# A change to a kernel

A Trainium2 kernel in raw Bass. Each change is traced through the code before it is run; then its result is given, and at the end why.

## The inputs

From the reference program:

~~~python
D_MODEL = 1024
BATCH = 1
SEQ = 256
DEPTH = 1
SSD_D_INNER = 1024
SSD_HEAD_DIM = 64
SSD_HEADS = SSD_D_INNER // SSD_HEAD_DIM
SSD_GROUPS = 2
SSD_STATE = 128
SSD_CONV = 4
SSD_CHUNK = 128
SSD_CONV_DIM = SSD_D_INNER + 2 * SSD_GROUPS * SSD_STATE
ATTN_HEAD_DIM = 128
ATTN_HEADS_PER_GROUP = 4
DILATED_GROUPS = ((128, 1), (512, 4), (2048, 16))
ATTN_HEADS = ATTN_HEADS_PER_GROUP * len(DILATED_GROUPS)
ATTN_WIDTH = ATTN_HEADS * ATTN_HEAD_DIM
ATTN_OUT_WIDTH = ATTN_HEADS_PER_GROUP * ATTN_HEAD_DIM
POOL_WINDOWS = (2, 4, 8, 16)
POOL_WIDTH = 1024
POOL_GROUP_WIDTH = POOL_WIDTH // len(POOL_WINDOWS)
N_BRANCHES = 3
D_FF = 4 * D_MODEL
EPS = 1e-6
IN_SIZES = (SSD_D_INNER, SSD_CONV_DIM, SSD_HEADS, ATTN_WIDTH, ATTN_WIDTH, ATTN_WIDTH, POOL_WIDTH, N_BRANCHES * D_MODEL)
IN_WIDTH = SSD_D_INNER + SSD_CONV_DIM + SSD_HEADS + 3 * ATTN_WIDTH + POOL_WIDTH + N_BRANCHES * D_MODEL
DEPTH_2 = 2
HEAD_DIM = 64
A_Q_HEADS = 8
A_KV_HEADS = 2
WINDOW = 128
N_BUCKETS = 32
def setup_inputs(seed=0):
    out = dict(first_inputs(seed))
    for name, value in second_inputs(seed + 1).items():
        if name != "x":
            out[name + "_2"] = value
    return out
def setup_inputs(seed=0):
    import zlib
    import numpy as np
    out = dict(_drawn_inputs(seed))
    spreads = {}
    factors = {'conv_b': 8.0,
     'd_skip': 6.009,
     'ssd_norm_w': 3.493,
     'q_norm_w': 7.292,
     'k_norm_w': 6.938,
     'pool_scale': 3.257,
     'rel_bias_2': 3.86,
     'norm_mix_w_2': 5.2,
     'norm_ffn_w_2': 6.277,
     'final_norm_w_2': 25.036,
     'attn_sinks_2': 48.611,
     'dn_norm_w_2': 8.0,
     'lru_conv_b_2': 39.894,
     'lru_gate_a_b_2': 200.0,
     'lru_gate_x_b_2': 64.0,
     'moe_router_b_2': 28.536}
    for name, (base, spread) in spreads.items():
        noise = np.random.default_rng([zlib.crc32(name.encode()), seed]).standard_normal(out[name].shape)
        drawn = base * np.exp(spread * noise) if base else spread * noise
        out[name] = jnp.asarray(drawn.astype(out[name].dtype))
    for name, factor in factors.items():
        out[name] = (out[name] * factor).astype(out[name].dtype)
    return out
~~~

## The kernel

This version passes the check below. Parts that the changes do not touch are left out, as marked.

~~~python
import math
from contextlib import ExitStack
import numpy as np
import concourse.bass as bass
from concourse import mybir
P = 128
F32 = mybir.dt.float32
F32R = mybir.dt.float32r
ACT = mybir.ActivationFunctionType
ALU = mybir.AluOpType
AX = mybir.AxisListType
D = 1024
S = 256
KT = D // P
TT = S // P
NEG = -1.0e30
# ... lines 17 to 23 left out
EXPERTS = 8
ROUNDS = TT * EXPERTS
# ... lines 26 to 35 left out
def constant_columns():
# ... lines 37 to 39 left out
    parts = {
# ... lines 41 to 47 left out
        "causal_neg": np.where(k <= m, 0.0, NEG),
        "causal64_neg": np.where((k <= m) & block, 0.0, NEG),
        "eps": np.full((P, 1), EPS),
# ... lines 51 to 56 stand in the diff
        if w == 1:
            parts["level1"] = -1.0 * (same & (m % 2 == 1) & (k % 2 == 0))
        else:
            parts[f"level{w}"] = same & (k % (2 * w) >= w) & (m % (2 * w) < w)
    for g, w in enumerate(POOL_WINDOWS):
        lag = m - k
        parts[f"pool_first{g}"] = ((lag >= 0) & (lag < w)) / np.minimum(m + 1.0, w) - (lag == 0)
# ... lines 64 to 106 left out
LATER_STAGES = ("ff1", "ff2", "ffn", "ffn_down", "cd_xy", "cd_y", "cd_sc", "cd_out")
# ... lines 108 to 110 left out
class Plan:
# ... lines 112 to 117 left out
    def add(self, name, chunks):
        self.stage[name] = (len(self.chunks), self.steps)
        for pieces, kt, n, steps in chunks:
            self.steps += steps
            per = PART // n
            first = len(self.parts)
            if name in SPLIT_STAGES:
                self.parts += [(len(self.chunks), k, min(k + per, kt)) for k in range(0, kt, per)]
            self.parts_of.append(range(first, len(self.parts)))
            self.chunks.append((pieces, kt, n, self.steps))
# ... lines 128 to 142 left out
    def down(name, a, rows, steps=1):
# ... lines 144 to 177 left out
    both = []
# ... lines 179 to 202 left out
    def __call__(self, ins, sem=None):
        sem = sem or self.step
# ... lines 205 to 207 left out
    def settle(self):
        self.eng.wait_ge(*self.last)
# ... lines 210 to 214 left out
SRAW, SX, SZ, SXC, SXX, SXD, SB, SST, SCB = 4096, 7296, 10368, 12416, 14464, 16512, 17536, 17792, 18816
SE, SMASK = 6144, 19416
FH, FT, FP = 2048, 13312, 15360
XN, EG, EH, ES, ESEL, ELAST, EROW, EY, MO, FROW = 10240, 12288, 13312, 14336, 15360, 15616, 15872, 16128, 17152, 18176
EROWS = (9216, 11264)
GATE1, GATE2, GATE_LAST, LAST_AT, LAST_TMP = 400, 402, 404, 406, 408
# ... lines 221 to 230 left out
LOUT, LRAW, LX, LY, LB, LR, LI, LA = 0, 3072, 5248, 7296, 9344, 12416, 14464, 16512
# ... lines 232 to 242 left out
UNITS = 6
HALVES = 2 * RING + 1
SLAB = 3072
SLAB_PART = SLAB // 2
SUMS_AT = {2: 5, 4: 1}
def build(nc, w, consts_dram, const_at, out, scratch):
    with ExitStack() as ctx:
        def sb(name, *shape):
            return ctx.enter_context(nc.sbuf_tensor(name, [P, *shape], F32))
        sems = {}
        def sem(name):
            if name not in sems:
                sems[name] = ctx.enter_context(nc.semaphore(name))
            return sems[name]
# ... lines 257 to 260 left out
        gain = sb("gain", D)
        shift = sb("shift", 2, 2 * KT)
# ... lines 263 to 265 left out
        router = sb("router", KT, EXPERTS)
        small = sb("small", 640)
        rounds = ctx.enter_context(nc.sbuf_tensor("rounds", [P, 3 + 2 * TT], mybir.dt.int32))
        slot_of = sb("slot_of", TT, ROUNDS + 1)
        h_low = ctx.enter_context(nc.sbuf_tensor("h_low", [P, KT, S], F32R))
        with ExitStack() as early:
            part_high = early.enter_context(nc.sbuf_tensor("part_high", [P, HIGHS, PART], F32R))
            slab, ada, arena_t, ring, hT = (
                early.enter_context(nc.sbuf_tensor(name, [P, *shape], F32))
# ... lines 275 to 277 left out
        with ExitStack() as rounded:
            _, arena_split, ring_low, h_high = (
                rounded.enter_context(nc.sbuf_tensor(name, [P, *shape], F32R))
# ... lines 281 to 286 left out
        def split_sb(name, *shape):
            return ctx.enter_context(nc.sbuf_tensor(name, [P, *shape], F32R))
        HALF = SLOT // 2
        w_high, w_low = split_sb("w_high", 3, HALF), split_sb("w_low", 2, HALF)
        tokens_hl = split_sb("tokens_hl", 2, KT, P)
# ... lines 292 to 294 left out
        ps = ctx.enter_context(nc.psum_tensor("ps", [P, 8, 512], F32))
        A = alloc_views(arena_t)
        slab_a = A(SLAB_AT, 3, 2 * D)
        slab_b = slab[:].rearrange("p a n -> p (a n)").rearrange("p (a n) -> p a n", n=D)
        TABLES = {"pool": ("pool_first0", "dist00", POOL_AT), "dist": ("dist00", "bucket_line", DIST_AT)}
        def con(name):
            o, n = const_at[name]
            return consts[:, o:o + n]
        def table(name):
            first, _, at = TABLES[name[:4]]
# ... lines 305 to 317 left out
        ident, ones = con("ident"), con("ones")
        plan = make_plan(w)
        slopes = alibi_slopes(HEADS)
        SPREAD = {"dt_bias": (0, 16), "a_log": (16, 16), "d_skip": (32, 16), "attn_sinks_2": (48, 8),
                  "dn_a_log_2": (56, 8), "dn_dt_bias_2": (64, 8), "moe_router_b_2": (72, 8)}
        def spr(name):
            o, n = SPREAD[name]
            return spread[:, o:o + n]
        ssd_ident16, ssd_causal16 = (arena_t[:, SMASK + 64 * i:SMASK + 64 * i + 64].bitcast(mybir.dt.bfloat16)
                                     for i in range(2))
# ... lines 328 to 338 stand in the diff
        def cd_tile(x_, k):
            return cd_tiles(x_, k, k + 1)
# ... lines 341 to 346 left out
        lin_done = sem("lin_done")
# ... lines 348 to 352 left out
        def lin0(name):
            return plan.stage[name][1]
# ... lines 355 to 375 left out
        def _(sp):
# ... lines 377 to 389 left out
            for i, (pieces, kt, n, _) in enumerate(plan.chunks):
# ... lines 391 to 403 left out
                for name, stage in (("dist", "v"), ("pool", "pool_mix")):
                    if i == plan.stage[stage][0]:
                        first, end, at = TABLES[name]
# ... lines 407 to 412 left out
                if i == plan.stage["qkv_b"][0]:
                    skew = bass.AP(tensor=scratch.tensor, offset=127, ap=[[8 * 384 - 1, P], [384, 8], [1, 256]])
                    sp.wait_ge(lin_done, lin0("ff2") + 8)
                    sp.dma_start(A(T5_OFF, 8, 256), skew).then_inc(sem("bias_in"), 16)
                for off, src in pieces:
                    m = src.shape[1] * src.shape[2]
                    dst = ring[:, i % RING, off:off + m].rearrange("p (k n) -> p k n", n=src.shape[2])
                    sp.dma_start(dst, src).then_inc(w_landed[i % RING], 16)
# ... lines 421 to 430 left out
            def expert_weights(before, e, from_half=0):
                for m in range(from_half, E_STEPS):
                    sp.wait_ge(sem("low_ready"), e * E_STEPS + (before * E_STEPS + m - HALVES + 1))
                    expert_half(e, m)
            for m in range(2 * RING):
                if m % 2 == 0:
                    sp.wait_ge(lin_done, plan.chunks[len(plan.chunks) - RING + m // 2][3])
                expert_half(0, m)
            sp.wait_ge(sem("routed"), 1)
            expert_half(0, 2 * RING)
# ... lines 441 to 447 stand in the diff
                    expert_weights(EXPERTS, e)
            sp.end_ifs()
            for t in range(TT):
                for h in range(2):
                    sl = slice(h * 512, (h + 1) * 512)
                    sp.wait_ge(sem("x_final"), 2 * TT + 2 * t + h + 1)
                    sp.dma_start(out[0, t * P:(t + 1) * P, sl], A(EROWS[t], D)[:, sl]).then_inc(out_written, 16)
            sp.wait_ge(out_written, 16 * 2 * TT)
# ... lines 456 to 465 left out
        def _(pool):
            first = ada_w[0].rearrange("(p k) n -> p k n", p=P)
# ... lines 468 to 483 left out
            for u in range(1, UNITS):
                pool.wait_ge(sem("mod_summed"), 2 * u + 1)
# ... lines 486 to 491 left out
                for j in range(2 * KT):
# ... lines 493 to 495 left out
                    rows = ada_w[u // 2].rearrange("(p k) n -> p k n", p=P)[:, j // 2, c:c + SLAB_PART]
                    pool.dma_start(slab[:, j % 2, :], rows).then_inc(sem(f"slab_full{j % 2}"), 16)
                if u == 3:
# ... lines 499 to 503 left out
                    pool.wait_ge(sem("operand_ready"), OPERAND_READY["beta_decay"])
# ... lines 505 to 507 left out
                    for t in range(TT):
                        pool.wait_ge(sem("kv_copied"), 2 + t + 1)
                        nc.gpsimd.tensor_tensor(by_head(kdec[:, t, :]), by_head(kbg[:, t, :]), per_token(SEG + 16, t), ALU.mult
                                                ).then_inc(sem("kv_scaled"), 1)
# ... lines 512 to 524 stand in the diff
            G = nc.gpsimd
            def two(c):
                return small[:, c:c + 2]
            top = two(568), two(570)
            gate = two(GATE1), two(GATE2)
# ... lines 530 to 537 left out
            for j in range(2):
                L(G.tensor_copy(rounds[:, 2 + TT * j:2 + TT * j + TT], top[j]))
                L(G.tensor_scalar(in_last[j], back[j], 0.5, None, ALU.is_ge))
# ... lines 541 to 544 left out
            L(G.tensor_tensor(two(LAST_AT), back[0], back[1], ALU.add))
            L.settle()
# ... lines 547 to 553 stand in the diff
            for j in range(2):
                L(G.tensor_tensor(gate[j], gate[j], in_last[j], ALU.subtract))
            L(G.tensor_tensor(two(GATE_LAST), in_last[0], in_last[1], ALU.add))
            pool.wait_ge(sem("pool_moved"), 16)
            pool.dma_start(A(EROW, TT * P), last_slots.rearrange("(a n) -> a n", a=1).broadcast_to([P, TT * P])
# ... lines 559 to 586 left out
        def _(pe):
# ... lines 588 to 592 left out
            def h_ready(u, t, k):
                pe.wait_ge(sem("h_odd" if k % 2 else "h_even"), (u - 1) * KT + 4 * t + k // 2 + 1)
# ... lines 595 to 699 left out
                                pe.wait_ge(sem("mod_taken"), unit + 2)
# ... lines 701 to 713 left out
                            mm.then_inc(sem("down_out"), 1)
# ... lines 715 to 726 left out
                mm.then_inc(sem("mod_summed"), 1)
# ... lines 728 to 732 left out
                mm.then_inc(sem("mod_summed"), 1)
# ... lines 734 to 738 left out
                mm.then_inc(sem("mod_summed"), 1)
# ... lines 740 to 743 left out
                mm.then_inc(sem("mod_summed"), 1)
            def turn_token(u, t):
                src = A(XN_OF[u], TT, D)
                pe.wait_ge(sem("x_scaled"), TT * u + t + 1)
                for k in range(KT):
                    mm = pe.transpose(ps[:, 4 * t + k % 2, (k // 2) * P:(k // 2 + 1) * P], src[:, t, k * P:(k + 1) * P],
                                      ident)
                mm.then_inc(sem("h_turned"), 1)
            def stay_awake(bank, n):
                for _ in range(n):
                    pe.matmul(ps[:, bank, :], ident, consts[:, 0:512], start=True, stop=True)
            def turn_first(t):
                pe.wait_ge(sem("x_scaled"), t + 1)
                for k in range(KT):
                    mm = pe.transpose(first_turned(t, k), A(XN_OF[0], TT, D)[:, t, k * P:(k + 1) * P], ident)
                mm.then_inc(sem("h_turned"), 1)
# ... lines 760 to 763 left out
                    pe.wait_ge(sem("mod_taken"), u + 2)
# ... lines 765 to 772 left out
            pe.wait_ge(sem("operand_ready"), OPERAND_READY["line_lhs"])
# ... lines 774 to 914 left out
            pe.wait_ge(sem("operand_ready"), OPERAND_READY["dtA"])
            pe.matmul(ps[:, 5, 0:32], con("until"), small[:, 32:64], start=True, stop=True)
            pe.matmul(ps[:, 5, 32:48], con("after"), dtA[:, 0, :], start=True, stop=True).then_inc(sem("product_done"), 1)
# ... lines 918 to 942 left out
                pe.wait_ge(sem("operand_ready"), OPERAND_READY[f"y_normed{t}"])
# ... lines 944 to 946 left out
                mm.then_inc(sem("product_done"), 1)
# ... lines 948 to 956 left out
            mm.then_inc(sem("product_done"), 1)
# ... lines 958 to 965 left out
            mm.then_inc(sem("product_done"), 1)
            token_part("z", 0, 3, z0)
            pe.wait_ge(sem("operand_ready"), OPERAND_READY["xs_taken"])
            token_part("z", 1, 0, z1)
            pe.wait_ge(sem("operand_ready"), OPERAND_READY["ssd_inputs"])
# ... lines 971 to 974 left out
            mm.then_inc(sem("product_done"), 1)
# ... lines 976 to 982 left out
            mm.then_inc(sem("product_done"), 1)
# ... lines 984 to 993 left out
                        pe.wait_ge(sem("operand_ready"), OPERAND_READY["yoff_out"])
# ... lines 995 to 1006 left out
                pe.wait_ge(sem("operand_ready"), OPERAND_READY[f"mix_done{t}"])
# ... lines 1008 to 1010 left out
                mm.then_inc(sem("product_done"), 1)
# ... lines 1012 to 1025 left out
                    pe.wait_ge(sem("gain_out"), 1)
# ... lines 1027 to 1045 left out
            pe.wait_ge(sem("gain_out"), 2)
# ... lines 1047 to 1114 left out
            pe.wait_ge(sem("operand_ready"), OPERAND_READY["dn_g"])
# ... lines 1116 to 1138 left out
                mm.then_inc(sem("product_done"), 1)
# ... lines 1140 to 1179 left out
            pe.wait_ge(sem("operand_ready"), OPERAND_READY["kb"])
# ... lines 1181 to 1309 left out
                        mm.then_inc(sem("down_out"), 1)
# ... lines 1311 to 1317 left out
                        pe.wait_ge(sem("gain_out"), 3)
# ... lines 1319 to 1323 left out
            def lru_product(at, g0):
                wt = A(at, KT, P)
                pe.wait_ge(sem("tables_in"), 64)
                for g in range(g0, g0 + 4):
                    if g >= 4:
                        pe.wait_ge(sem("lru_gate"), 2 * (g - 3))
                    else:
                        pe.wait_ge(sem("vector2"), 1 + g // 2)
# ... lines 1332 to 1335 left out
                    mm.then_inc(sem("product_done"), 1)
            for c in range(7):
# ... lines 1338 to 1343 left out
                if c == 1:
                    pe.wait_ge(sem("gain_out"), 4)
                name, first = (("cd_xy", 0), ("cd_y", 3), ("cd_sc", 4))[(c >= 3) + (c >= 4)]
                feature_chunk(name, c - first, 2 * (c % 2) if c else 6, first_of=None if c else 4)
# ... lines 1348 to 1366 stand in the diff
            pe.matmul(ps[:, 1, 8:16], con("until"), mask[:, 1, :], start=False, stop=True).then_inc(sem("routed"), 1)
            pe.matmul(ps[:, 7, 0:8], ones, mask[:, 0, :], start=True, stop=False)
            pe.matmul(ps[:, 7, 0:8], ones, mask[:, 1, :], start=False, stop=True).then_inc(sem("routed"), 1)
            xn, hidden = A(XN, TT, D), A(EH, 2, 512)
# ... lines 1371 to 1383 left out
            def number_tokens():
                for t in range(TT):
                    mm = pe.matmul(ps[:, 4, 0:1], select[:, t, :], con("token_number")[:, t:t + 1], start=(t == 0),
                                   stop=(t == TT - 1))
                mm.then_inc(sem("routed"), 1)
            def turn_fetched():
                for k in range(KT):
# ... lines 1391 to 1398 stand in the diff
                def last_product(m, acts, k0):
                    high, low = (a.rearrange("p (k n) -> p k n", n=D) for a in half_of(m)[1:])
                    pe.wait_ge(sem("high_ready"), i * E_STEPS + (m + 1))
                    for h in range(2):
                        sl = slice(h * 512, (h + 1) * 512)
# ... lines 1404 to 1436 left out
                                pe.wait_ge(sem("tokens_low"), i * 2 + (half + 1))
# ... lines 1438 to 1456 left out
            pe.wait_ge(sem("tokens_low"), n_rounds * 2 + 2)
# ... lines 1458 to 1461 left out
                              start=True, stop=True).then_inc(sem("product_done"), 1)
        @block.scalar
        def _(act):
            L = Lane(act, sem("act_step"))
            eps = con("eps")
            def f(o, i, fn, s=None, **kw):
                L(nc.scalar.activation(o, i, fn, **kw), s)
            def copy(o, i, s=None):
                L(nc.scalar.copy(o, i), s)
# ... lines 1471 to 1476 left out
            def root_table():
                f(small[:, 630:631], eps, ACT.Sqrt)
            def half_squares(u, t, h):
                sl = slice(h * 512, (h + 1) * 512)
                ss, root = small[:, 626 + t:627 + t], small[:, 632 + t:633 + t]
                f(A(XN_OF[u], TT, D)[:, t, sl], x[:, t, sl], ACT.Square, accum_out=ss)
                L.settle()
                if h == 0:
                    f(root, ss, ACT.Identity, bias=eps, scale=1.0 / D)
                else:
                    f(root, ss, ACT.Sqrt, sem("norm_root"), bias=root, scale=1.0 / D)
                L.settle()
            def turned_odd(u, t, tiles=range(1, KT, 2)):
                dst = A(H_OF[u], KT, S) if u in H_OF else hT
                act.wait_ge(sem("h_turned"), TT * u + t + 1)
                for k in tiles:
                    f(dst[:, k, t * P:(t + 1) * P], ps[:, 4 * t + k % 2, (k // 2) * P:(k // 2 + 1) * P], ACT.Identity,
                      sem("h_odd"), scale=shift[:, u % 2, k:k + 1],
# ... lines 1495 to 1498 left out
            def norm_stage(u):
                root_table()
                act.wait_ge(sem("mod_taken"), u + 2)
                for t in range(TT):
                    for h in range(2):
                        if u not in H_OF and (t, h) == (1, 1):
                            turned_odd(u, 0)
                        act.wait_ge(sem("x_added"), 4 * (u - 1) + 2 * t + h + 1)
                        half_squares(u, t, h)
                if u in H_OF:
                    order = ((0, 1), (0, 3), (1, 1), 0, (1, 3), 1, (0, 5), (1, 5), 2, (0, 7), (1, 7), 3)
                    turned = 0
                    for step in order:
                        if step in range(4):
                            act.wait_ge(sem("h_odd"), (u - 1) * KT + turned)
                            act.wait_ge(sem("h_even"), (u - 1) * KT + 4 + step + 1)
                            h_high(u, step)
                        else:
                            turned_odd(u, step[0], step[1:])
                            turned += 1
                else:
                    turned_odd(u, 1)
                act.wait_ge(sem("mod_summed"), 2 * u + 3)
                copy(gain[:], ps[:, 2:4, :].rearrange("p a n -> p (a n)"), sem("gain_out"))
# ... lines 1523 to 1546 left out
                act.wait_ge(sem("mod_taken"), (r + 1) // 2)
# ... lines 1548 to 1570 left out
            act.wait_ge(sem("h_turned"), 2)
# ... lines 1572 to 1685 left out
            act.wait_ge(sem("product_done"), PRODUCT_DONE["acum_mm"])
# ... lines 1687 to 1710 left out
            act.wait_ge(sem("product_done"), PRODUCT_DONE["cb_mm"])
# ... lines 1712 to 1717 left out
            act.wait_ge(sem("product_done"), PRODUCT_DONE["state_mm"])
# ... lines 1719 to 1767 left out
                act.wait_ge(sem("product_done"), PRODUCT_DONE[f"y_turned{t}"])
# ... lines 1769 to 1780 left out
                act.wait_ge(sem("product_done"), PRODUCT_DONE[f"mix_turned{t}"])
# ... lines 1782 to 1834 left out
            def raw_copy(g):
                act.wait_ge(lin_done, lin0("qkv_b") + g + 1)
                copy(pair(raw, g)[:, :, 3:259], ps[:, g % 2, :].rearrange("p (a b) -> p a b", a=2), sem("ab_out1"))
# ... lines 1838 to 1887 left out
            act.wait_ge(sem("product_done"), PRODUCT_DONE["dn_gc"])
# ... lines 1889 to 1913 left out
            act.wait_ge(sem("product_done"), PRODUCT_DONE["dn_gcb"])
# ... lines 1915 to 1938 left out
            for ci in range(4):
# ... lines 1940 to 1944 left out
                if ci % 2:
                    L.settle()
                    f(A(DSQ + 512 * t, 512), o_[:, t, :], ACT.Square, sem("dn_osq"))
                    act.wait_ge(sem("operand_ready"), OPERAND_READY[f"dn_oss{t}"])
                    f(small[:, 448 + 8 * t:456 + 8 * t], small[:, 432 + 8 * t:440 + 8 * t], ACT.Sqrt, sem("act_params"),
                      bias=eps, scale=1.0 / 64)
# ... lines 1951 to 1981 left out
            def lru_sigmoid(name, ns):
                for n in ns:
                    act.wait_ge(sem("product_done"), PRODUCT_DONE[f"{name}{n // 2}"])
                    f(A(LR if name == "lru_a" else LI, KT, S)[:, n, :],
                      ps[:, 4 + n // 2, (n % 2) * S:(n % 2 + 1) * S], ACT.Sigmoid, sem("lru_gate"),
                      bias=col("lru_gate_a_b_2" if name == "lru_a" else "lru_gate_x_b_2", n))
# ... lines 1988 to 1990 left out
            for c in range(7):
# ... lines 1992 to 1994 left out
                if c == 4:
                    L.settle()
                    for n in range(KT):
                        f(A(LA, KT, S)[:, n, :], A(LR, KT, S)[:, n, :], ACT.Exp, sem("scalar2") if n == KT - 1 else None,
                          scale=small[:, 408 + n:409 + n])
# ... lines 2000 to 2009 left out
                    act.wait_ge(sem("vector2"), 3)
# ... lines 2011 to 2018 left out
                for j in range(2):
# ... lines 2020 to 2022 left out
                    if g < 4:
# ... lines 2024 to 2027 left out
                        for n in (2 * g, 2 * g + 1):
                            f(A(LX, KT, S)[:, n, :], raw[:, n, 0:S], ACT.Identity, sem("cd_out1") if n % 2 else None,
                              scale=col("lru_conv_w_2", n), bias=col("lru_conv_b_2", n))
# ... lines 2031 to 2038 left out
            cd_high(4, A(LH + 1536, 512), 6)
            feed(cd_out + 1)
# ... lines 2041 to 2052 stand in the diff
            def modulated(n, k):
                act.wait_ge(sem("gathered"), n)
                nc.scalar.activation(A(EG, KT, P)[:, k, :], ps[:, 0, k * P:(k + 1) * P], ACT.Identity,
                                     scale=shift[:, 1, k:k + 1], bias=shift[:, 1, KT + k:KT + k + 1])
# ... lines 2057 to 2067 stand in the diff
                    p = half_at(m)
                    landed = (16 * uses[p // 2] if half_landed[p] is w_landed[min(p // 2, RING - 1)] else 0)
                    act.wait_ge(half_landed[p], i * (16 * ROUND_USES) + (landed + 16 * (m // HALVES + 1)))
# ... lines 2071 to 2100 left out
                        f(root, ss, ACT.Sqrt, sem("norm_root"), bias=root, scale=1.0 / D)
                    L.settle()
        @block.vector
        def _(dve):
            L = Lane(dve, sem("dve_step"))
            V = nc.vector
            def tt(o, a, b, op, s=None):
                L(V.tensor_tensor(o, a, b, op), s)
            def ts(o, a, c1, op, c2=None, op2=None, s=None):
                if op2 is None:
                    L(V.tensor_scalar(o, a, c1, None, op), s)
                else:
                    L(V.tensor_scalar(o, a, c1, c2, op, op2), s)
            def stt(o, a, c, b, op, op2, s=None):
                L(V.scalar_tensor_tensor(out=o, in0=a, scalar=c, in1=b, op0=op, op1=op2), s)
            def copy(o, i, s=None):
                L(V.tensor_copy(o, i), s)
            def first_take(h):
                dve.wait_ge(sem("cols_out"), len(row_n))
                dve.wait_ge(sem("mod_summed"), h + 1)
                four, more = slice(4 * h, 4 * h + 4), KT + 4 * h
# ... lines 2122 to 2139 left out
                dve.wait_ge(sem("h_turned"), TT)
# ... lines 2141 to 2160 left out
                   A(REL_AT, 8)[0:33, :].unsqueeze(2).broadcast_to([33, 8, P]), ALU.mult, sem("operand_ready"))
# ... lines 2162 to 2205 left out
                dve.wait_ge(sem("mod_summed"), 2 * u + 2)
# ... lines 2207 to 2211 left out
                copy(shift[:, u % 2, KT:2 * KT], sums[:, 0:KT], sem("mod_taken"))
            def norm_rstd(u, t):
                dve.wait_ge(sem("norm_root"), TT * u + t + 1)
# ... lines 2215 to 2217 left out
                ts(A(XN_OF[u], TT, D)[:, t, :], x[:, t, :], small[:, 602 + t:603 + t], ALU.mult, s=sem("x_scaled"))
            def turned_even(u, t, tiles=range(0, KT, 2)):
                dst = A(H_OF[u], KT, S) if u in H_OF else hT
                dve.wait_ge(sem("h_turned"), TT * u + t + 1)
# ... lines 2222 to 2225 left out
                       s=sem("h_even"))
# ... lines 2227 to 2243 left out
            def residual(u, tmp, last, chunk=None, parts=()):
                def add(t, h):
                    sl = slice(h * 512, (h + 1) * 512)
                    if t + h < 2:
                        dve.wait_ge(sem("down_out"), 9 + 3 * (u - 1) + 2 * t + h + 1)
                    else:
                        dve.wait_ge(lin_done, last)
                    tt(tmp[:, t, sl], gain[:, sl], ps[:, 4 + 2 * t + h, :], ALU.mult)
                    L.settle()
                    tt(x[:, t, sl], x[:, t, sl], tmp[:, t, sl], ALU.add, sem("x_added"))
                def norm(t):
                    norm_rstd(u, t)
                    norm_apply(u, t)
                add(0, 0)
                add(0, 1)
                add(1, 0)
                if u in H_OF:
                    add(1, 1)
                    norm(0)
                    norm(1)
                    turned_even(u, 0)
                    turned_even(u, 1)
                    for r in range(4):
                        h_lows(u, (r,))
                        if r in parts:
                            feed(chunk, r, r + 1)
                else:
                    norm(0)
                    add(1, 1)
                    turned_even(u, 0)
                    norm(1)
                    turned_even(u, 1)
# ... lines 2276 to 2282 left out
                            dve.wait_ge(sem("down_out"), 3 * i + 2 * t + h + 1)
# ... lines 2284 to 2290 left out
                        tt(mix[:, t, :], mix[:, t, :], tmp[:, t, :], ALU.add, sem("operand_ready") if i == 2 else None)
# ... lines 2292 to 2839 left out
            for c in range(7):
# ... lines 2841 to 2870 left out
                else:
                    if c in (1, 2):
# ... lines 2873 to 2876 left out
                        L(V.memset(small[:, 638:639], 0.0), sem("vector2"))
# ... lines 2878 to 2893 left out
            feed(cd_out + 1, 3)
            for j in range(14, 16):
                slab_add(5, j)
            slabs_end()
            for i in range(2):
# ... lines 2899 to 2937 stand in the diff
                for t in range(TT):
                    ins = V.tensor_scalar(select[:, t, :], con("slot_number"), slot_of[:, t, bass.ds(i, 1)], None,
                                          ALU.is_equal)
                return ins
            build_selection(0).then_inc(sem("selected"), 1)
            dve.wait_ge(sem("routed"), 3)
            L(V.tensor_reduce(best[:, 0:1], ps[:, 7, 0:8], AX.X, ALU.max))
            L.settle()
            ts(best[:, 1:2], best[:, 0:1], P + 0.5, ALU.is_gt, 1.0 * EXPERTS, ALU.mult)
# ... lines 2947 to 2968 stand in the diff
                for k in tiles:
                    ins = V.tensor_scalar(gathered[:, k, :], ps[:, k // 4, (k % 4) * P:(k % 4 + 1) * P],
                                          shift[:, 1, k:k + 1], shift[:, 1, KT + k:KT + k + 1], ALU.mult, ALU.add)
                return ins
            def gathered_low(n, four):
                dve.wait_ge(sem("tokens_high"), n)
                V.tensor_tensor(tokens_hl[:, 1, four], A(EG, KT, P)[:, four], tokens_hl[:, 0, four].bitcast(F32),
                                ALU.subtract).then_inc(sem("tokens_low"), 1)
# ... lines 2977 to 2999 stand in the diff
                    dve.wait_ge(lin_done, i * E_STEPS + (plan.steps + 4 * f + 4))
                    if f >= 2:
# ... lines 3002 to 3004 left out
                for m in range(E_STEPS):
# ... lines 3006 to 3010 left out
                    V.tensor_tensor(low, whole, high.bitcast(F32), ALU.subtract).then_inc(sem("low_ready"), 1)
# ... lines 3012 to 3018 left out
                    if m == 12:
                        dve.wait_ge(sem("routed"), i + 4)
                        V.tensor_copy(rounds[:, 2 + 2 * TT:3 + 2 * TT], ps[:, 4, 0:1]).then_inc(sem("slot_tokens"), 1)
# ... lines 3022 to 3040 left out
            for t in range(TT):
                for h in range(2):
                    sl = slice(h * 512, (h + 1) * 512)
# ... lines 3044 to 3046 left out
            for t in range(TT):
# ... lines 3048 to 3050 left out
                for h in range(2):
                    sl = slice(h * 512, (h + 1) * 512)
# ... lines 3053 to 3079 left out
~~~

## The check

Each version is built for the chip and then run in the instruction-level simulator with its race detector on. The run must end, and the outputs must be finite and agree with the reference within bounds. A version can fail by a data race, a semaphore race, a deadlock, NaN or inf, wrong values, a read of memory that it has not written, or a refusal by the build. The simulator fills memory that was never written with NaN and refuses most reads of bytes that still belong to an earlier tile.

## Change 1, to the kernel above

~~~diff
--- before.py
+++ after.py
@@ -51,6 +51,9 @@
         "eight_down": np.tile(8.0 - np.arange(8), (P, 1)),
         "slot_number": np.tile(np.arange(P) * 1.0, (P, 1)),
         "token_number": np.arange(P)[:, None] + P * np.arange(TT)[None, :],
+        "earlier": np.tile((np.arange(8)[:, None] < np.arange(8)[None, :]).reshape(1, 64), (P, 1)),
+        "first_rank": np.tile(np.arange(8) - 7.0, (P, 1)),
+        "second_rank": np.tile(np.arange(8) - 5.0, (P, 1)),
     }
     for w in LEVELS:
         same = (k // (2 * w)) == (m // (2 * w))
@@ -328,11 +331,14 @@
         ident16, causal16 = (arena_t[:, DMASK + 64 * i:DMASK + 64 * i + 64].bitcast(mybir.dt.bfloat16) for i in range(2))
         OPERAND_READY = {name: i + 1 for i, name in enumerate((
             "line_lhs", "dtA", "xs_taken", "ssd_inputs", "yoff_out", "y_normed0", "y_normed1", "mix_done0", "mix_done1",
-            "dn_g", "beta_decay", "kb", "dn_oss0", "dn_oss1"))}
+            "dn_g", "beta_decay", "kb", "dn_oss0", "dn_oss1", "router_bias"))}
         PRODUCT_DONE = {name: i + 1 for i, name in enumerate((
             "acum_mm", "xs_turned", "cb_mm", "state_mm", "yoff_mm", "y_turned0", "y_turned1",
             "mix_turned0", "mix_turned1", "dn_gc", "dn_beta", "dn_gcb", *(f"lru_{x_}{g}" for x_ in "ax" for g in range(4)),
-            *(f"last_{t}{h}" for t in range(TT) for h in range(2))))}
+            "router_shift", *(f"last_{t}{h}" for t in range(TT) for h in range(2))))}
+        VECTOR2 = {name: i + 1 for i, name in enumerate((
+            "conv0", "conv1", "lru_neg", "token_root0", "token_root1", "chosen", "margin", "rounds", "rows"))}
+        ROUTER_W, ROUTER_T, ROUTER_B, GREATER, RANK = MO + 64, MO + 128, MO + 200, MO + 256, MO + 400
         def cd_tiles(x_, k0, k1):
             off = ((LR if k0 < KT else LOUT) + k0 * S) if x_ == 0 else (LX + k0 * S if k0 < KT else LOW_SC + (k0 - KT) * S)
             return AR(off, (k1 - k0) * S)
@@ -441,7 +447,7 @@
             expert_weights(0, 0, HALVES)
             with sp.Fori(1, EXPERTS) as e:
                 expert_weights(0, e)
-            sp.wait_ge(sem("vector2"), 6)
+            sp.wait_ge(sem("vector2"), VECTOR2["rounds"])
             more = sp.value_load(rounds[0:1, 1:2], min_val=0, max_val=EXPERTS)
             with sp.If(more > 0):
                 with sp.Fori(0, EXPERTS) as e:
@@ -512,13 +518,14 @@
                         pool.wait_ge(sem("kv_scaled"), 2 * t + 1)
                         nc.gpsimd.tensor_tensor(by_head(kbg[:, t, :]), by_head(kbg[:, t, :]), per_token(SBG, t), ALU.mult
                                                 ).then_inc(sem("kv_scaled"), 1)
-            four = slice(0, 4)
-            pool.wait_ge(sem("gathered_ready"), 1)
-            nc.gpsimd.tensor_copy(tokens_hl[:, 0, four], A(EG, KT, P)[:, four]).then_inc(sem("tokens_high"), 1)
-            pool.wait_ge(sem("tokens_high"), 1)
-            nc.gpsimd.tensor_tensor(tokens_hl[:, 1, four], A(EG, KT, P)[:, four], tokens_hl[:, 0, four].bitcast(F32),
-                                    ALU.subtract).then_inc(sem("tokens_low"), 1)
-            pool.wait_ge(sem("vector2"), 6)
+            for n in range(2):
+                four = slice(4 * n, 4 * n + 4)
+                pool.wait_ge(sem("gathered_ready"), n + 1)
+                nc.gpsimd.tensor_copy(tokens_hl[:, 0, four], A(EG, KT, P)[:, four]).then_inc(sem("tokens_high"), 1)
+                pool.wait_ge(sem("tokens_high"), n + 1)
+                nc.gpsimd.tensor_tensor(tokens_hl[:, 1, four], A(EG, KT, P)[:, four], tokens_hl[:, 0, four].bitcast(F32),
+                                        ALU.subtract).then_inc(sem("tokens_low"), 1)
+            pool.wait_ge(sem("vector2"), VECTOR2["rows"])
             n_rounds = pool.value_load(rounds[0:1, 0:1], min_val=EXPERTS, max_val=ROUNDS)
             slot_token = rounds[:, 2 + 2 * TT:3 + 2 * TT].bitcast(mybir.dt.uint32)
             L = Lane(pool, sem("pool_step"))
@@ -547,7 +554,7 @@
             L(G.tensor_scalar(two(LAST_AT), two(LAST_AT), -1.0, None, ALU.add))
             L.settle()
             pool.dma_start(last_slots.rearrange("(p t) -> p t", t=TT), two(LAST_AT)).then_inc(sem("pool_moved"), 16)
-            pool.wait_ge(sem("vector2"), 7)
+            pool.wait_ge(sem("scalar2"), 5)
             for j in range(2):
                 L(G.tensor_tensor(in_last[j], in_last[j], gate[j], ALU.mult))
             L.settle()
@@ -1348,19 +1355,27 @@
             pe.wait_ge(sem("lru_gate"), 16)
             down_parts("cd_out", 3, cd_tile, lambda k: pe.wait_ge(sem("pair_split"), PAIRS0["cd"] + k // 2 + 1), 5)
             pe.wait_ge(sem("mod_taken"), 7)
+            def turn_raw(t, h):
+                pe.wait_ge(sem("x_added"), 16 + 2 * t + h + 1)
+                for k in range(4 * h, 4 * h + 4):
+                    mm = pe.transpose(ps[:, 4 * t + h, (k % 4) * P:(k % 4 + 1) * P], x[:, t, k * P:(k + 1) * P], ident)
+                mm.then_inc(sem("h_turned"), 1)
+            def router_logits(t):
+                for k in range(KT):
+                    pe.wait_ge(sem("h_even" if t else "h_odd"), 4 * KT + 1 + k // 4)
+                    mm = pe.matmul(ps[:, 6, t * 8:(t + 1) * 8], hT[:, k, t * P:(t + 1) * P], A(ROUTER_W, KT, EXPERTS)[:, k, :],
+                                   start=(k == 0), stop=(k == KT - 1))
+                return mm
+            turn_raw(0, 0)
+            turn_raw(0, 1)
+            turn_raw(1, 0)
+            turn_raw(1, 1)
+            pe.wait_ge(sem("operand_ready"), OPERAND_READY["router_bias"])
+            pe.matmul(ps[:, 7, 16:24], ones, A(ROUTER_B, EXPERTS), start=True, stop=True).then_inc(sem("product_done"), 1)
+            router_logits(0)
+            router_logits(1).then_inc(sem("routed"), 1)
             modulation_gain()
-            turn_token(5, 0)
-            for t in range(TT):
-                for k in range(KT):
-                    if (t, k) == (0, 4):
-                        stay_awake(7, 2)
-                        turn_token(5, 1)
-                    h_ready(5, t, k)
-                    mm = pe.matmul(ps[:, 6, t * 8:(t + 1) * 8], hT[:, k, t * P:(t + 1) * P], router[:, k, :],
-                                   start=(k == 0), stop=(k == KT - 1))
-            mm.then_inc(sem("routed"), 1)
-            stay_awake(7, 2)
-            pe.wait_ge(sem("vector2"), 4)
+            pe.wait_ge(sem("vector2"), VECTOR2["chosen"])
             mask = A(MO, TT, EXPERTS)
             pe.matmul(ps[:, 1, 0:8], con("until"), mask[:, 0, :], start=True, stop=True)
             pe.matmul(ps[:, 1, 8:16], ones, mask[:, 0, :], start=True, stop=False)
@@ -1391,8 +1406,9 @@
                     mm = pe.transpose(ps[:, k // 4, (k % 4) * P:(k % 4 + 1) * P], xn[:, 0, k * P:(k + 1) * P], ident)
                 mm.then_inc(sem("gathered"), 1)
             pe.wait_ge(sem("selected"), 1)
+            pe.wait_ge(sem("x_scaled"), TT * UNITS)
             gather(sem("gathered"))
-            pe.wait_ge(sem("vector2"), 6)
+            pe.wait_ge(sem("vector2"), VECTOR2["rounds"])
             pe.wait_ge(sem("gain_out"), 5)
             n_rounds = pe.value_load(rounds[0:1, 0:1], min_val=EXPERTS, max_val=ROUNDS)
             with pe.Fori(0, n_rounds) as i:
@@ -2041,12 +2057,28 @@
             for i in range(2):
                 cd_high(5, A(LB + 2048 + 512 * i, 512), 8 + 2 * i)
             feed(cd_out + 2)
-            norm_stage(5)
+            root_table()
+            def raw_copy(h):
+                act.wait_ge(sem("h_turned"), TT * 5 + h + 1)
+                copy(hT[:, 4 * h:4 * h + 4, 0:P], ps[:, h, :].rearrange("p (k n) -> p k n", n=P), sem("h_odd"))
+            act.wait_ge(sem("mod_taken"), 7)
+            for t, h in ((0, 0), (0, 1), (1, 0), (1, 1)):
+                if (t, h) == (1, 1):
+                    raw_copy(0)
+                    raw_copy(1)
+                act.wait_ge(sem("x_added"), 16 + 2 * t + h + 1)
+                half_squares(5, t, h)
+            for t in range(TT):
+                act.wait_ge(sem("vector2"), VECTOR2[f"token_root{t}"])
+                f(A(XN, TT, D)[:, t, :], x[:, t, :], ACT.Copy, sem("x_scaled"), scale=small[:, 602 + t:603 + t])
+            f(small[:, 630:631], eps, ACT.Sigmoid)
             act.wait_ge(sem("x_scaled"), TT * 6)
             act.dma_start(token_rows.rearrange("(t p) n -> p t n", p=P), A(XN, TT, D)).then_inc(sem("rows_moved"), 16)
-            act.wait_ge(sem("vector2"), 5)
-            for t in range(TT):
-                f(small[:, 500 + t:501 + t], small[:, 502 + t:503 + t], ACT.Exp, sem("scalar2"))
+            act.wait_ge(sem("mod_summed"), 13)
+            copy(gain[:], ps[:, 2:4, :].rearrange("p a n -> p (a n)"), sem("gain_out"))
+            act.wait_ge(sem("vector2"), VECTOR2["margin"])
+            f(small[:, GATE1:GATE1 + 2], small[:, 502:504], ACT.Sigmoid, sem("scalar2"), scale=-1.0)
+            f(small[:, GATE2:GATE2 + 2], small[:, 502:504], ACT.Sigmoid, sem("scalar2"))
             def gathered_high(n):
                 act.wait_ge(sem("gathered_ready"), n)
                 nc.scalar.copy(tokens_hl[:, 0], A(EG, KT, P)).then_inc(sem("tokens_high"), 1)
@@ -2057,11 +2089,17 @@
             def store_output(block, copied):
                 act.wait_ge(sem("expert_out"), copied)
                 act.dma_start(expert_rows[bass.ds(block * P, P), :], A(EY, D)).then_inc(sem("rows_moved"), 16)
-            act.wait_ge(sem("vector2"), 6)
+            act.wait_ge(sem("vector2"), VECTOR2["rounds"])
             n_rounds = act.value_load(rounds[0:1, 0:1], min_val=EXPERTS, max_val=ROUNDS)
             act.wait_ge(sem("rows_moved"), 32)
             act.dma_start(A(FROW, D), w["final_norm_w_2"].rearrange("(a n) -> a n", a=1).broadcast_to([P, D])
                           ).then_inc(sem("rows_moved"), 16)
+            act.wait_ge(sem("gathered"), 2)
+            for k in range(4, KT):
+                if k == KT - 1:
+                    act.wait_ge(sem("gathered_ready"), 1)
+                f(A(EG, KT, P)[:, k, :], ps[:, 1, (k - 4) * P:(k - 3) * P], ACT.Identity,
+                  sem("gathered_ready") if k == KT - 1 else None, scale=shift[:, 1, k:k + 1], bias=shift[:, 1, KT + k:KT + k + 1])
             with act.Fori(0, n_rounds) as i:
                 for m in range(E_STEPS):
                     whole, high, _ = half_of(m)
@@ -2899,39 +2937,82 @@
                 cd_low(i + 5, flat(yd[:, 2 * i:2 * i + 2, :]), 8 + 2 * i)
             feed(cd_out + 2)
             modulation_take(5, col("norm_ffn_w_2", 8, 8))
-            residual(5, A(LI, TT, D), lin0("cd_out") + 6)
-            dve.wait_ge(sem("routed"), 1)
+            by_expert = lambda c: shift[:, 1, c:c + KT].unsqueeze(2).broadcast_to([P, KT, EXPERTS])
+            L.settle()
+            tt(A(ROUTER_W, KT, EXPERTS), router[:], by_expert(0), ALU.mult)
+            tt(A(ROUTER_T, KT, EXPERTS), router[:], by_expert(KT), ALU.mult)
+            L.settle()
+            bias = A(ROUTER_B, EXPERTS)
+            L(V.tensor_reduce(bias, A(ROUTER_T, KT, EXPERTS).rearrange("p k e -> p e k"), AX.X, ALU.add))
+            L.settle()
+            tt(bias[0:1], bias[0:1], spr("moe_router_b_2")[0:1], ALU.add, sem("operand_ready"))
+            tmp = A(LI, TT, D)
+            def add(t, h):
+                sl = slice(h * 512, (h + 1) * 512)
+                if t + h < 2:
+                    dve.wait_ge(sem("down_out"), 9 + 3 * 4 + 2 * t + h + 1)
+                else:
+                    dve.wait_ge(lin_done, lin0("cd_out") + 6)
+                tt(tmp[:, t, sl], gain[:, sl], ps[:, 4 + 2 * t + h, :], ALU.mult)
+                L.settle()
+                tt(x[:, t, sl], x[:, t, sl], tmp[:, t, sl], ALU.add, sem("x_added"))
+            def token_root(t):
+                dve.wait_ge(sem("norm_root"), TT * 5 + t + 1)
+                L(V.reciprocal(small[:, 602 + t:603 + t], small[:, 632 + t:633 + t]), sem("vector2"))
+            add(0, 0)
+            add(0, 1)
+            add(1, 0)
+            token_root(0)
+            add(1, 1)
+            for h in range(2):
+                dve.wait_ge(sem("h_turned"), TT * 5 + 2 + h + 1)
+                copy(hT[:, 4 * h:4 * h + 4, P:2 * P], ps[:, 4 + h, :].rearrange("p (k n) -> p k n", n=P), sem("h_even"))
+            token_root(1)
+            dve.wait_ge(sem("product_done"), PRODUCT_DONE["router_shift"])
+            copy(bias, ps[:, 7, 16:24])
+            L.settle()
             lg = small[:, 504:520].rearrange("p (t e) -> p t e", t=2)
-            eq = small[:, 520:536].rearrange("p (t e) -> p t e", t=2)
-            rank = con("eight_down").unsqueeze(1).broadcast_to([P, 2, 8])
+            spare = small[:, 520:536].rearrange("p (t e) -> p t e", t=2)
             pick = [small[:, 536 + 16 * i:552 + 16 * i].rearrange("p (t e) -> p t e", t=2) for i in range(2)]
             top, best = [small[:, 568 + 2 * i:570 + 2 * i] for i in range(2)], small[:, 572:574]
-            tt(lg, ps[:, 6, 0:16].rearrange("p (t e) -> p t e", t=2),
-               spr("moe_router_b_2").unsqueeze(1).broadcast_to([P, 2, 8]), ALU.add)
-            L.settle()
-            for i in range(2):
-                L(V.tensor_reduce(top[i], lg, AX.X, ALU.max))
-                L.settle()
-                for t in range(TT):
-                    stt(eq[:, t, :], lg[:, t, :], top[i][:, t:t + 1], con("eight_down"), ALU.is_equal, ALU.mult)
-                L.settle()
-                L(V.tensor_reduce(best, eq, AX.X, ALU.max))
-                L.settle()
-                tt(pick[i], eq, best.unsqueeze(2).broadcast_to([P, 2, 8]), ALU.is_equal)
-                L.settle()
-                if i == 0:
-                    stt(lg, pick[0], 2.0 * NEG, lg, ALU.mult, ALU.add)
-                    L.settle()
+            both = lambda name: con(name).unsqueeze(1).broadcast_to([P, TT, EXPERTS])
+            dve.wait_ge(sem("routed"), 1)
+            for t in range(TT):
+                stt(lg[:, t, :], ps[:, 6, 8 * t:8 * t + 8], small[:, 602 + t:603 + t], bias, ALU.mult, ALU.add)
+            L.settle()
+            greater = A(GREATER, TT, EXPERTS, EXPERTS)
+            pairs = [P, TT, EXPERTS, EXPERTS]
+            tt(greater, lg.unsqueeze(3).broadcast_to(pairs), lg.unsqueeze(2).broadcast_to(pairs), ALU.is_ge)
+            L.settle()
+            tt(greater, greater, con("earlier").rearrange("p (a b) -> p a b", b=EXPERTS).unsqueeze(1).broadcast_to(pairs),
+               ALU.mult)
+            L.settle()
+            ahead, behind = (A(RANK + 16 * i, TT, EXPERTS) for i in range(2))
+            L(V.tensor_reduce(ahead, greater.rearrange("p t a b -> p t b a"), AX.X, ALU.add))
+            L(V.tensor_reduce(behind, greater, AX.X, ALU.add))
+            L.settle()
+            tt(ahead, ahead, behind, ALU.subtract)
+            L.settle()
             mask = A(MO, TT, EXPERTS)
-            tt(mask, pick[0], pick[1], ALU.add, sem("vector2"))
+            tt(mask, ahead, both("second_rank"), ALU.is_lt, sem("vector2"))
+            tt(pick[0], ahead, both("first_rank"), ALU.is_equal)
+            L(V.memset(slot_of[:, :, ROUNDS:], -1.0))
+            L(V.tensor_reduce(top[0], lg, AX.X, ALU.max))
+            L.settle()
+            tt(pick[1], mask, pick[0], ALU.subtract)
+            ts(spare, mask, -1.0, ALU.add, NEG, ALU.mult)
+            L.settle()
+            tt(lg, lg, spare, ALU.add)
+            L.settle()
+            L(V.tensor_reduce(top[1], lg, AX.X, ALU.min))
+            L.settle()
             tt(small[:, 502:504], top[1], top[0], ALU.subtract, sem("vector2"))
-            L(V.memset(slot_of[:, :, ROUNDS:], -1.0))
             dve.wait_ge(sem("routed"), 2)
             ranks = ps[:, 1, 0:16].rearrange("p (t e) -> p t e", t=2)
-            tt(lg, ranks, mask, ALU.mult)
+            tt(spare, ranks, mask, ALU.mult)
             L.settle()
             for r in range(TT):
-                ts(slot_of[:, :, r * EXPERTS:(r + 1) * EXPERTS], lg, -1.0 - P * r, ALU.add)
+                ts(slot_of[:, :, r * EXPERTS:(r + 1) * EXPERTS], spare, -1.0 - P * r, ALU.add)
             L.settle()
             select = A(ESEL, TT, P)
             def build_selection(i):
@@ -2947,22 +3028,17 @@
             L.settle()
             ts(best[:, 0:1], best[:, 1:2], 1.0 * EXPERTS, ALU.add)
             L.settle()
-            copy(rounds[:, 0:2], best)
-            over = A(MO + 64, TT, EXPERTS)
-            ts(over, lg, P + 0.5, ALU.is_gt, 1.0 * (EXPERTS - 1) * P, ALU.mult)
-            L.settle()
-            tt(over, over, lg, ALU.add)
-            L.settle()
-            stt(over, rank, -1.0 * P, over, ALU.mult, ALU.add)
+            copy(rounds[:, 0:2], best, sem("vector2"))
+            over = A(RANK + 32, TT, EXPERTS)
+            ts(over, spare, P + 0.5, ALU.is_gt, 1.0 * (EXPERTS - 1) * P, ALU.mult)
+            L.settle()
+            tt(over, over, spare, ALU.add)
+            L.settle()
+            stt(over, both("eight_down"), -1.0 * P, over, ALU.mult, ALU.add)
             L.settle()
             for j in range(2):
                 tt(pick[j], pick[j], over, ALU.mult)
-                L.settle()
-                L(V.tensor_reduce(top[j], pick[j], AX.X, ALU.add))
-                L.settle()
-                ts(top[j], top[j], (EXPERTS + 1.0) * P - 1.0, ALU.add)
-            L.settle()
-            L(V.memset(small[:, 638:639], 0.0), sem("vector2"))
+            L.settle()
             gathered = A(EG, KT, P)
             def modulate(n, tiles):
                 dve.wait_ge(sem("gathered"), n)
@@ -2977,23 +3053,15 @@
             def copy_half(h):
                 sl = slice(h * 512, (h + 1) * 512)
                 V.tensor_tensor(A(EY, D)[:, sl], ps[:, 4 + h, :], gain[:, sl], ALU.mult).then_inc(sem("expert_out"), 1)
+            modulate(1, range(0, 4)).then_inc(sem("gathered_ready"), 1)
+            for j in range(2):
+                L(V.tensor_reduce(top[j], pick[j], AX.X, ALU.add))
+            L.settle()
+            for j in range(2):
+                ts(top[j], top[j], (EXPERTS + 1.0) * P - 1.0, ALU.add)
+            L.settle()
+            L(V.memset(small[:, 638:639], 0.0), sem("vector2"))
             n_rounds = dve.value_load(rounds[0:1, 0:1], min_val=EXPERTS, max_val=ROUNDS)
-            for h in range(2):
-                modulate(h + 1, range(4 * h, 4 * h + 4)).then_inc(sem("gathered_ready"), 1)
-            first, second = small[:, GATE1:GATE1 + 2], small[:, GATE2:GATE2 + 2]
-            e = small[:, 500:502]
-            dve.wait_ge(sem("scalar2"), 5)
-            ts(first, e, 1.0, ALU.add)
-            L.settle()
-            L(V.reciprocal(first, first))
-            L.settle()
-            tt(second, e, first, ALU.mult, sem("vector2"))
-            dve.wait_ge(sem("gathered_ready"), 2)
-            dve.wait_ge(sem("tokens_low"), 1)
-            V.tensor_copy(tokens_hl[:, 0, 4:8], gathered[:, 4:8]).then_inc(sem("tokens_high"), 1)
-            dve.wait_ge(sem("tokens_high"), 2)
-            V.tensor_tensor(tokens_hl[:, 1, 4:8], gathered[:, 4:8], tokens_hl[:, 0, 4:8].bitcast(F32), ALU.subtract
-                            ).then_inc(sem("tokens_low"), 1)
             with dve.Fori(0, n_rounds) as i:
                 def hidden_product(f):
                     dve.wait_ge(sem("moe_silu"), i * GU + (f + 1))
~~~

### Trace

1. Hunks in order.
- Constants: "earlier" [P,64], "first_rank" and "second_rank" [P,8].
- Names: `OPERAND_READY["router_bias"]`=15; `PRODUCT_DONE["router_shift"]`=21, so `last_*` become 22 to 25; `VECTOR2` 1..9; arena offsets from MO=17152.
- SP: waits `rounds`.
- Pool: splits both token halves, waits `rows`, and later `scalar2` 5.
- PE: `turn_raw` on banks 0, 1, 4, 5; shift product in bank 7; logits in bank 6; `modulation_gain()` moved later; `x_scaled` wait before `gather`.
- ACT: half squares, raw copies, token scaling, gain, sigmoids, modulation of tiles 4..7.
- DVE: folded router, residual written out, rank by pairwise comparison, gates and second token half removed.

2. `vector2`. `conv0`, `conv1` and `lru_neg` match the existing waits 1, 2 and 3. DVE then increments in program order: `token_root(0)` 4, `token_root(1)` 5, mask 6, margin 7, `copy(rounds...)` 8, final memset 9. Every changed waiter uses a name. The gate increment is gone, and pool's old wait of 7 is now `scalar2` 5. The removed Exp pair took `scalar2` from 3 to 5, and the two Sigmoids do the same. Closed.

3. `h_turned` stood at 10. The four `turn_raw` calls give 11 to 14. ACT waits `TT * 5 + h + 1` = 11, 12; DVE waits 13, 14. `h_odd` and `h_even` stand at 4*KT = 32. Each gets two increments, and PE waits `4 * KT + 1 + k // 4`: k=0 gives 33, k=3 gives 33, k=7 gives 34. The token-0 half of `hT` comes from ACT (`h_odd`) and the token-1 half from DVE (`h_even`), as `router_logits` selects. Closed.

4. Do raw transposes overwrite banks still read? `add(t, h)` reads bank 4+2t+h. `turn_raw(1, 0)` writes bank 4 after `x_added` 19, and bank 4 was read by increment 17. `turn_raw(1, 1)` writes bank 5 after 20; bank 5 was read by 18. Logits (bank 6) and the shift product (bank 7) follow the wait for 20, so reads of 6 and 7 have ended. Banks 0 and 1 follow `mod_taken` 7 and the `pair_split` waits; their earlier readers are in omitted lines. The later count product in bank 1 follows `h_odd` 34, after `raw_copy(1)`. DVE reads bank 7 columns 16:24 after `product_done` 21, and PE returns to bank 7 only after `chosen`. No collision found.

5. Is there a cycle among the three engines? ACT does squares (0,0), (0,1), (1,0), two raw copies, then (1,1). DVE does adds 17, 18, 19, then waits `norm_root` 11, which ACT gives after 18. `add(1, 1)` needs no ACT step. DVE waits `h_turned` 13 and 14, which PE gives after `x_added` 19 and 20. `token_root(1)` needs ACT's square (1,1), which needs 20. Then the shift product needs `operand_ready` 15, given before the residual. None closes a cycle.

6. Folded router. `L.settle()` stands after `modulation_take`, so `shift` has landed; the Trainium skill's VectorE page says a same-engine read after write needs such a semaphore. `ROUTER_W` = router times scale, and `ROUTER_T` = router times shift. The reduction over k plus the router bias on partition 0 only, summed by `ones`, gives sum(shift*router)+b once per row. `bias` is overwritten after `product_done` 21. PE reads `ROUTER_W` after `operand_ready` 15. Logit = rstd * raw + bias, algebraically the old value. The `router` load wait is in omitted lines.

7. Arena: `ROUTER_W` 17216..17280, `ROUTER_T` 17280..17344, `ROUTER_B` 17352..17360, `GREATER` 17408..17536, `RANK` 17552..17584, `over` 17584..17600. They are disjoint and below FROW 18176. The early writes lie in the LA range 16512..18560 while `cd_out` products run. `cd_tiles` names LR, LOUT and LX, none of which reaches there; `LOW_SC` is also read and its value is left out. This stays a residual risk.

8. Ranking. `greater[a,b]` = lg[a] >= lg[b], kept for a<b. `ahead[b]` sums a, `behind[a]` sums b. Rank = ahead + (7-e-behind), so rank 0 is ahead-behind = e-7 and rank<2 is ahead-behind < e-5: exactly the two constants. For e=0, all others smaller: behind=7, difference -7, selected first. Ties go to the lower index. Patterns have three free dimensions, which fits the skill's tensor layout, and one SBUF access per operand starts at partition 0. Settles separate the dependent steps.

9. Margin: `spare` = (mask-1)*NEG is 0 for chosen and +1e30 otherwise, so the min is the second logit. Sigmoid(-diff)=1/(1+e) and Sigmoid(diff)=e/(1+e), the old gates. `spare` then holds ranks*mask and feeds `slot_of` and `over`, as `lg` did. `both("eight_down")` equals the old `rank`.

10. `x_scaled` 11 and 12 now come from ACT. ACT waits `token_root`, which DVE issues after its first ten increments, so a wait for 12 needs both new ones. PE waits 12 before `gather`. ACT waits 12 before the row DMA. `gain` is rewritten after ACT has waited `x_added` 20 and `mod_summed` 13, so no add still reads it. Closed.

11. `modulation_gain()` now follows `routed` 1. SP then issues `expert_half(0, 2 * RING)`. Does that slot overlie what the gain sum reads? The allocation tuple puts `hT` straight after `ring`, and `hT` is what the logits finish reading at `routed` 1; the slot's address and the gain sum's operands are left out. No overlap is shown.

12. First tokens. DVE modulates tiles 0..3 from bank 0 after `gathered` 1. ACT modulates 4..7 from bank 1 after `gathered` 2, and holds its last tile for `gathered_ready` 1, so the increments are ordered 1, 2. Pool gives `tokens_high` and `tokens_low` 1, 2, matching the loop's `i * 2 + (half + 1)`. Bank 1's rank read ended before `selected`. PE's half 1 waits `tokens_low` 2, which follows ACT's read of bank 1 and pool's reads of EG, so later fetched tokens are ordered behind them. Pool touches no PSUM.

13. Can pool hang? It now needs `gathered_ready` 2 before `rows`. ACT must first pass `rows_moved` 32, of which one 16 is printed (token rows). The other 16 is in omitted lines; were it issued by pool after this point, a cycle would form, but nothing printed says so. Pool's printed DMAs following it with a visible semaphore use `pool_moved`. DVE's `rows` increment does not wait for pool or for `gathered_ready` 2.

14. Pool reads `top`, which is settled before the `rows` memset, and the gates after `scalar2` 5. `rounds` is written at count 8, and its readers wait 8 or 9; DVE's own `value_load` follows settles.

15. No printed line shows a failure. The riskiest new access is ACT's read of bank 1 into EG, closed by `act.wait_ge(sem("gathered"), 2)` and by pool's wait for `gathered_ready` 2. Residual doubts are `LOW_SC`, the extra expert slot and the unseen `rows_moved` increment. The forecast is a pass.

Verdict before the run: it passes the check (chance of passing: 74 in 100).

### Result

The version passed the check. It also gave the right result on a Trainium2 chip.

## Why change 1 passed

A near version failed with a semaphore race:

~~~text
SemaphoreRace: Activation (I-11384) increments semaphore 133:gathered_ready from 1 to 2 and is not ordered after Pool (I-1227)'s wait for it >= 1, which can be met by DVE (I-14017) (incremented it to 1) and also by this update: on hardware the wait may pass after either.
~~~

From that version to this one:

~~~diff
--- before.py
+++ after.py
@@ -2097,4 +2097,6 @@
             act.wait_ge(sem("gathered"), 2)
             for k in range(4, KT):
+                if k == KT - 1:
+                    act.wait_ge(sem("gathered_ready"), 1)
                 f(A(EG, KT, P)[:, k, :], ps[:, 1, (k - 4) * P:(k - 3) * P], ACT.Identity,
                   sem("gathered_ready") if k == KT - 1 else None, scale=shift[:, 1, k:k + 1], bias=shift[:, 1, KT + k:KT + k + 1])
~~~

The easiest place to break is `gathered_ready`, which two engines now raise. DVE adds 1 after `modulate(1, range(0, 4))` and ACT adds 1 after tile 7. Pool's first trip waits for 1 and reads `A(EG, KT, P)[:, 0:4]`, so that wait must not pass before DVE's increment.

In the near version ACT's last wait before its increment was `gathered` 2. Neither that nor ACT's earlier wait for `vector2` 8 shows that DVE has finished `modulate(1, range(0, 4))`, which DVE issues after both `build_selection(0)` and `copy(rounds[:, 0:2], best, sem("vector2"))`. The message names DVE (I-14017), ACT (I-11384) and Pool's wait (I-1227), which either increment could meet. If ACT came first, Pool could copy tiles 0 to 3 before DVE had written them; that outcome was not run.

This version puts `act.wait_ge(sem("gathered_ready"), 1)` before tile 7 when `k == KT - 1`. ACT's increment therefore follows DVE's: value 1 means DVE's half is written, and value 2 means both halves are. The wait closes no cycle, since DVE's increment needs only `gathered` 1 and DVE's earlier work.

The deciding rule comes from the message: an increment that could meet a wait meant for another engine's increment must be ordered after that wait or after that increment. The Trainium skill's overview agrees that engines are ordered only by semaphores. The chip run also gave the right result.

The trace in hindsight. The forecast was right. Step 12 decided it: ACT "holds its last tile for `gathered_ready` 1, so the increments are ordered 1, 2", which is exactly the line that the near version lacks. The recount agrees on `router_shift` 21, `router_bias` 15, `h_turned` 11 to 14, `rows` 9 and `over` at 17584 to 17600.

Steps 4, 6, 7, 11 and 13 each left something to omitted lines: earlier readers of banks 0 and 1, the router load, `LOW_SC`, the extra expert slot, and the other 16 of `rows_moved`. The pass settles that the last causes no deadlock and that the simulator found no race in the others; the chip run shows a right result there, not the absence of every race.

To carry over. When work behind a counting semaphore is split between two engines, check for each wait value meant for one engine's increment that the other's cannot reach it; an engine whose increment could meet such a wait must first be ordered after the earlier increment or after the wait that counts it.
